# A change to a kernel

A Trainium2 kernel in raw Bass. Each change is traced through the code before it is run; then its result is given, and at the end why.

## The inputs

From the reference program:

~~~python
D_MODEL = 1024
BATCH = 1
SEQ = 512
DEPTH = 1
D_CONV = D_MODEL
CONV_K = 3
HEAD_DIM = 64
N_HEADS = D_MODEL // HEAD_DIM
N_KV_HEADS = 4
GROUP = N_HEADS // N_KV_HEADS
D_ATTN = N_HEADS * HEAD_DIM
D_KV = N_KV_HEADS * HEAD_DIM
WINDOW = 128
BLOCK = 128
ROPE_THETA = 10000.0
D_FF = 2816
N_MOD = 9
EPS = 1e-6
ADA_INIT = 0.5
NEG_INF = -1e30
IN_SPLITS = [D_CONV, D_CONV, D_CONV, D_ATTN, D_KV, D_KV, D_MODEL, D_MODEL]
IN_OFFSETS = [int(o) for o in np.cumsum(IN_SPLITS)[:-1]]
D_IN = int(sum(IN_SPLITS))
MIX_WIDTH = D_MODEL
NSA_WIDTH = MIX_WIDTH // 2
NSA_HEAD_DIM = 64
NSA_HEADS = NSA_WIDTH // NSA_HEAD_DIM
NSA_KV_HEADS = 2
NSA_GROUP = NSA_HEADS // NSA_KV_HEADS
NSA_KV_WIDTH = NSA_KV_HEADS * NSA_HEAD_DIM
CMP_STRIDE = 16
CMP_BLOCK = 2 * CMP_STRIDE
CMP_HIDDEN = 4 * NSA_HEAD_DIM
SEL_BLOCK = 64
N_SELECT = 16
WINDOW_2 = 512
Q_BLOCK = 128
FORCED_SCORE = 1.0e4
MLSTM_WIDTH = MIX_WIDTH - NSA_WIDTH
MLSTM_HEADS = 4
MLSTM_V_DIM = MLSTM_WIDTH // MLSTM_HEADS
def setup_inputs(seed=0):
    out = dict(first_inputs(seed))
    for name, value in second_inputs(seed + 1).items():
        if name != "x":
            out[name + "_2"] = value
    return out
def setup_inputs(seed=0):
    import zlib
    import numpy as np
    out = dict(_drawn_inputs(seed))
    spreads = {}
    factors = {'g_ffn1': 4.738,
     'sinks': 8.0,
     'g_ffn2': 4.909,
     'cmp_pos_k_2': 52.788,
     'cmp_pos_v_2': 7.582,
     'conv_b_2': 6.631,
     'mlstm_norm_2': 3.897,
     'mix_norm_post_2': 3.607,
     'xattn_norm_pre_2': 4.443,
     'mem_norm_2': 2.742,
     'xattn_norm_post_2': 13.285,
     'ffn_norm_pre_2': 11.202,
     'ffn_norm_post_2': 22.535}
    for name, (base, spread) in spreads.items():
        noise = np.random.default_rng([zlib.crc32(name.encode()), seed]).standard_normal(out[name].shape)
        drawn = base * np.exp(spread * noise) if base else spread * noise
        out[name] = __import__('jax').numpy.asarray(drawn.astype(out[name].dtype))
    for name, factor in factors.items():
        out[name] = (out[name] * factor).astype(out[name].dtype)
    return out
~~~

## The kernel

This version passes the check below. Parts that the changes do not touch are left out, as marked.

~~~python
from contextlib import ExitStack
import numpy as np
import concourse.bass as bass
from concourse import mybir
F32 = mybir.dt.float32
F32R = mybir.dt.float32r
ALU = mybir.AluOpType
ACT = mybir.ActivationFunctionType
AX = mybir.AxisListType.X
P = 128
S = 512
D = 1024
DT = D // P
NT = S // P
# ... lines 15 to 74 left out
def build(nc, ten):
    ctx = ExitStack()
    with ctx:
# ... lines 78 to 100 left out
        zeros = sb("zeros", [P, 256])
        c_act = sb("c_act", [P, DT])
        ones = sb("ones", [P, P])
# ... lines 104 to 111 left out
        square_pair = sb("square", [P, 2, S])
        square = [square_pair[:, k, :] for k in range(2)]
        sumsq = sb("sumsq", [P, S])
# ... lines 115 to 120 left out
        ps = ctx.enter_context(nc.psum_tensor("ps", [P, 8, S], F32))
# ... lines 122 to 162 left out
        with ExitStack() as s:
# ... lines 164 to 172 left out
            aT = sumsq[:].rearrange("p (i n) -> p i n", n=P)
# ... lines 174 to 191 left out
            with ExitStack() as t:
# ... lines 193 to 195 left out
                square4 = [*square, *normed]
# ... lines 197 to 213 left out
        scratch = nc.dram_tensor("bias_rows", (8, P, NDIST), F32, kind="Internal").ap()
# ... lines 215 to 234 left out
        sq_ready, sumsq_step = sem("sq_ready"), sem("sumsq_step")
# ... lines 236 to 244 left out
        relb_ready, brow_sum, brow_copied = sem("relb_ready"), sem("brow_sum"), sem("brow_copied")
# ... lines 246 to 285 left out
        items += [("cross", h, pair, 0) for h in range(4) for pair in range(2)]
# ... lines 287 to 343 left out
        def _(sp):
# ... lines 345 to 374 left out
            sp.wait_ge(brow_copied, 8)
# ... lines 376 to 407 left out
        def _(pe):
            norms, halves = [0], [0]
            def mm(out, lhsT, rhs, start=True, stop=True):
                return nc.tensor.matmul(out, lhsT, rhs, start=start, stop=stop)
# ... lines 412 to 432 left out
            def last_block(b, hi, lo, tiles=DT, offset=0, begin=None):
# ... lines 434 to 436 left out
                for u in range(2):
                    cut = slice(u * P, u * P + P)
                    out = ps[:, 2 * k + u, :]
                    for t in range(tiles):
                        if u == 1 and t == tiles - 2:
                            (begin or begin_stats)()
# ... lines 443 to 461 left out
            def keep_warm(n):
                for _ in range(n):
                    mm(ps[:, 6, 0:P], ones[:], zeros[:, 0:P])
            def add_columns(src, blocks=NT, stop=False):
                for i in range(blocks):
                    last = mm(ps[:, 4, i:i + 1], src[:, i * P:i * P + P], ones[:, 0:1], False,
                              stop and i == blocks - 1)
                return last
            def begin_stats(blocks=NT):
                mm(ps[:, 4, 0:blocks], zeros[:, 0:P], ones[:, 0:blocks], True, False)
                pe.wait_ge(sumsq_step, 5 * (norms[0] + 1))
                add_columns(sumsq, blocks)
            def begin_stats_alone():
                nn = norms[0]
                mm(ps[:, 4, 0:NT], zeros[:, 0:P], ones[:, 0:NT], True, False)
                for t in range(6):
                    pe.wait_ge(sq_ready, DT * nn + t + 1)
                    last = add_columns(square[t % 2] if t else sumsq)
                    if t:
                        last.then_inc(sumsq_step, 1)
            def end_sums(blocks=NT):
                nn = norms[0]
                pe.wait_ge(sq_ready, DT * nn + DT - 1)
                add_columns(square[0], blocks)
                pe.wait_ge(sq_ready, DT * nn + DT)
                add_columns(square[1], blocks, stop=True).then_inc(ms_ready, 1)
# ... lines 488 to 493 left out
            def stats(blocks=NT, begun=False):
                if not begun:
                    begin_stats(blocks)
# ... lines 497 to 499 left out
            def begin_two_stats():
                mm(ps[:, 4, 0:2 * NT], zeros[:, 0:P], ones[:, 0:2 * NT], True, False)
                pe.wait_ge(sumsq_step, 5 * (norms[0] + 1))
                add_columns(sumsq)
                pe.wait_ge(gsum_step, 5)
                for i in range(NT):
                    mm(ps[:, 4, NT + i:NT + i + 1], gsum[:, i * P:i * P + P], ones[:, 0:1], False, False)
            def two_stats():
                nn = norms[0]
                for e in range(2):
                    pe.wait_ge(sq_ready, DT * nn + DT - 1 + e)
                    for i in range(NT):
                        last = mm(ps[:, 4, i:2 * NT:NT], square[e][:, i * P:i * P + P], gfinal2[:, e, :],
# ... lines 513 to 521 left out
            def ada_columns(g):
                pe.wait_ge(ada_step, DT * (g + 1))
                for j in range(DT):
                    last = mm(ps[:, 7, g * DT + j:g * DT + j + 1], ada_acc[g % 2][:, j * P:j * P + P],
                              ones[:, 0:1])
# ... lines 527 to 613 left out
                        else:
                            i = 2 * n + a
                            cut = slice(i * P, i * P + P)
                            for e in range(2):
                                t = 2 * j + e
                                last = mm3(out, qx_hi[:, t, cut], qx_lo[:, t, cut], mn_hi[:, t, :],
                                           mn_lo[:, t, :], e == 0, e == 1)
                    last.then_inc(scores_ready, 1)
                def turn(g):
                    pe.wait_ge(probs_ready, g + 1)
                    if g > g0:
                        pe.wait_ge(pt_ready, g)
                    for a in range(2):
                        for k, w in key_tiles(g):
                            last = nc.tensor.transpose(turned_to(g, w, k + P)[:, a, k:],
                                                       sc(g)[:, a, k:k + w], ident)
                    last.then_inc(turned, 1)
                def product(g):
                    ph, j, n, br = items[g]
                    pe.wait_ge(pt_ready, g + 1)
                    if ph == "cross":
                        if n == 0 and j >= 2:
                            pe.wait_ge(out_lo, outs_before[g] - 2)
                        for a in range(2):
                            m = (2 * n + a) * P
                            for e in range(2):
                                for i in range(2):
                                    f = j * 256 + e * P
                                    last = mm(ps[:, sums_bank(g) + e, m:m + P], vx[:, i, f:f + P],
                                              pt(g)[:, a, i * P:i * P + P], i == 0, i == 1)
                        last.then_inc(pv_done, 1)
                        return
                    if n == 0 and br == 0 and ph == "sparse":
                        pe.wait_ge(out_lo, outs_before[g])
                    elif n == 0 and br == 0 and j >= 2:
                        pe.wait_ge(out_lo, outs_before[g] - 1)
                    tiles = key_tiles(g)
                    for i, (k, w) in enumerate(tiles):
                        for a in range(2):
                            out = ps[64 * a:64 * a + 64, sums_bank(g), n * P:n * P + P]
                            if ph == "local":
                                f = (j // 4) * P + 64 * a
                                v = v1[:, (n - 1 if n else 0) + i, f:f + 64]
                                start, stop = i == 0, i == len(tiles) - 1
                            elif br == 0:
                                v = vcmp[0:w, 64 * a:64 * a + 64]
                                start, stop = True, False
                            else:
                                f = (br - 1) * P + 64 * a
                                v = vv[:, i, f:f + 64]
                                start, stop = False, br == 2 and i == len(tiles) - 1
                            last = mm(out, v, pt(g)[0:w, a, k:k + P], start, stop)
                    last.then_inc(pv_done, 1)
                scores(g0)
                for r in first_parts(g0):
                    part(r)
                if items[g0][0] == "sparse":
                    pe.wait_ge(block_used, used(AT["nqb"]))
                if items[g0][0] == "local":
                    pe.wait_ge(block_used, used(AT["v"]))
                scores(g0 + 1)
                scores(g0 + 2)
                for g in range(g0, g1):
                    if g + 3 < g1:
                        scores(g + 3)
                    parts = fill_parts(g) if fill is not None else []
                    for r in parts:
                        part(r)
                    if parts:
                        turn(g)
                    if g > g0:
                        product(g - 1)
                    if not parts:
                        turn(g)
                product(g1 - 1)
            for k in range(START):
                pe.wait_ge(filled, 1)
                mm(ps[:, 6, k:k + 1], ones[:], ones[:, 0:1]).then_inc(block_done, 1)
            pe.wait_ge(sel_in, 32)
            pe.wait_ge(relb_ready, 1)
# ... lines 694 to 712 stand in the diff
                last = mm(ps[:, 5, i * P:i * P + P], rinv[:, i:i + 1].to_broadcast([P, P]), ident)
            last.then_inc(rstd_ready, 1)
            norms[0] += 1
            keep_warm(4 * WARM)
            ada_columns(1)
            keep_warm(5 * WARM)
            ffn(0, AT["ffn1"], 0)
            act = [(act_hi, act_lo)] * 2
            stats(begun=True)
            with pe.Fori(0, 6) as i:
                for k in range(2):
                    block_fm(AT["conv"] // 2 + i, k, act, (act_ready, 8))
            mix = [(act_hi, act_lo), (hid_hi, hid_lo)]
            with pe.Fori(0, 4) as i:
                for k in range(2):
                    block_fm(AT["zconv"] // 2 + i, k, mix, (hid_ready, FT))
            def rotate(r, k):
                pe.wait_ge(unrot_ready, r + 1)
                pe.wait_ge(consts_in, 16)
                if r:
                    pe.wait_ge(rope_done, r)
                for u in range(2):
                    last = mm(ps[:, 4 + u, :], const("rot"), unrot[k][:, u, :])
                last.then_inc(rot_sum, 1)
            for r in range(5):
                b = AT["q"] + r
                block_fm(b // 2, b % 2, act)
                if r:
                    rotate(r - 1, (b - 1) % 2)
            block_tm(AT["v"] // 2, 1, act_hi, act_lo, between=lambda: rotate(4, 0))
            pe.wait_ge(qk_lo, 5)
            attention(0, L1, AT["za"])
            pe.wait_ge(out_lo, outs_before[L1])
            with pe.Fori(0, 2) as i:
                for k in range(2):
                    block_fm(AT["attnproj"] // 2 + i, k, [(hid_hi, hid_lo)] * 2)
            for q in range(3):
                block_fm(AT["out1"] // 2 + q // 2, q % 2, act, (act_ready, 16))
            last_block(AT["out1"] + 3, act_hi, act_lo)
            stats(begun=True)
            ffn(1, AT["ffn2"], 24, begin=begin_two_stats)
            two_stats()
            block_fm(AT["kvc"] // 2, 0, act, (act_ready, 32))
            pe.wait_ge(split_lo, AT["misc"] + 1)
            pe.wait_ge(block_used, used(AT["misc"]) - START)
            for t in range(DT):
                mm(ps[:, 2, :], w_hi[1][:, t, 0:P], act_hi[:, t, :], t == 0, False)
                mm(ps[:, 2, :], w_hi[1][:, t, 0:P], act_lo[:, t, :], False, False)
                last = mm(ps[:, 2, :], w_lo[1][:, t, 0:P], act_hi[:, t, :], False, t == DT - 1)
            last.then_inc(block_done, 1)
            def shift_forget():
                pe.wait_ge(block_used, used(AT["misc"]))
                mm(ps[0:P - FROW, 6, :], ident[:, FROW:P], irow[:]).then_inc(mp.sem, mp.one("shift"))
            block_tm(AT["vv"] // 2, 0, act_hi, act_lo, between=shift_forget)
            wait(ca, "gsig")
            wait(md, "nabs")
            for i in range(NT):
                last = nc.tensor.transpose(ps[:, 6, i * P:i * P + P], gsig[:, i * P:i * P + P], ident)
            last.then_inc(cp.sem, cp.one("gateT"))
            pe.wait_ge(block_used, used(AT["kvc"]))
            for u in range(2):
                last = mm(ps[:, 4 + u, :], const("swap"), kvc[:, u, :])
            last.then_inc(cp.sem, cp.one("swap"))
            block_fm(AT["kk"] // 2, 1, act)
            wait(md, "a")
            for i in range(NT):
                last = nc.tensor.transpose(ps[:, 7, i * P:i * P + P], irow[:, i * P:i * P + P], ident)
            last.then_inc(mp.sem, mp.one("aT"))
            block_fm(AT["nqa"] // 2, 0, act)
            block_fm(AT["mq"] // 2, 1, act)
            def compress(e):
                wait(cd, f"lo{e}")
                for half in range(2):
                    b = CMP[2 * e + half]
                    pe.wait_ge(split_lo, b + 1)
                    for t in range(DT):
                        j, k = 8 * half + t, b % 2
                        out = ps[0:62, 4 + e, 0:256]
                        mm(out, cb_hi[e][:, j, :], w_hi[k][:, t, :], j == 0, False)
                        mm(out, cb_lo[e][:, j, :], w_hi[k][:, t, :], False, False)
# ... lines 793 to 843 left out
            def maximum(h, bank):
                row = slice(32 * h, 32 * h + 1)
                mm(ps[:, bank, :], ones[row, :], frow[row, :]).then_inc(mp.sem, mp.one(f"max{h}"))
            def sum_squares(h):
                wait(ma, f"square{h}")
                mm(ps[32 * h:32 * h + 32, 2, :], ones[:, 0:32], square4[h]) \
# ... lines 850 to 855 left out
            for s in steps8:
# ... lines 857 to 865 left out
                for c in (2 * s, 2 * s + 1):
                    h, kb, e = mlstm_item(c)
                    mm(ps[32 * h:32 * h + 32, 7, kb * P:S], ones[:, 0:32], wt[c % 4][:, kb * P:S],
# ... lines 869 to 922 left out
            for q in range(8):
# ... lines 924 to 930 left out
                if q == 3:
                    begin_stats()
# ... lines 933 to 949 left out
        def _(act):
# ... lines 951 to 968 left out
            def squares(t, src, n=S):
                nn = norms[0]
                if t == 0:
                    if nn:
                        act.wait_ge(ms_ready, nn)
                    fn(sumsq[:, 0:n], src, ACT.Square).then_inc(sq_ready, 1)
                    norms[0] += 1
                    return
                nn -= 1
                if t == DT - 2:
                    fn(warm[:], eps[:, 0:1], ACT.Sqrt)
                if t >= 3 or nn:
                    act.wait_ge(sumsq_step, 5 * nn + max(0, t - 2))
                fn(square[t % 2][:, 0:n], src, ACT.Square).then_inc(sq_ready, 1)
# ... lines 983 to 1012 left out
                        fn(silu[k][:], ps[:, 2 * k, :], ACT.Silu).then_inc(silu_ready, 1)
                    peeled = int(second_split and third == 0)
                    for k in range(2 * peeled):
                        step(0, k)
                    with act.Fori(peeled, n // 2) as i:
                        for k in range(2):
                            step(i, k)
                    s += n // 2
                    if third < 2:
                        with act.Fori(0, 2) as i:
                            for k in range(2):
                                hi(s + i + k, 1 - k)
                    else:
                        residual_squares(2 * s, source, gained=gained)
            def residual_squares(b0, source, gained=False):
                for q in range(4):
                    b = b0 + q
                    hi_next(b)
                    if q == 3:
                        count["half"] += 1
                        act.wait_ge(half_used, count["half"])
                        squares(6, source[:, 6, :])
                    act.wait_ge(block_used, used(b))
                    for t in (2 * q, 2 * q + 1):
                        if t != 6:
                            squares(t, source[:, t, :])
                        if gained:
                            gained_squares(t, source[:, t, :])
            def attention(g0, g1, fill=None):
                def exps(g):
                    act.wait_ge(negmax_ready, g + 1)
                    nk = nkeys(g)
                    for a in range(2):
                        last = fn(sc(g)[:, a, 0:nk], sc(g)[:, a, 0:nk], ACT.Exp,
                                  bias=nmx[g % 3][:, a:a + 1], accum_out=den[g % 3][:, a:a + 1])
                    if items[g][0] == "local":
                        last = fn(sinke[g % 3][:], sinkd[g % 3][:], ACT.Exp)
                    last.then_inc(exp_done, 1)
                def copy(g):
                    act.wait_ge(turned, g + 1)
                    if g - g0 >= 2:
                        act.wait_ge(pv_done, g - 1)
                    rows, width = min(nkeys(g), P), P * len(key_tiles(g))
                    fn(pt(g)[0:rows, :, 0:width], turned_to(g, rows, width)).then_inc(pt_ready, 1)
                def outs(g):
                    target = {"local": hid_hi, "sparse": nq_hi, "cross": act_hi}[items[g][0]]
                    for t, bank in out_tiles(g):
                        act.wait_ge(pv_done, g + 1)
                        fn(target[:, t, :], ps[:, bank, :]).then_inc(out_hi, 1)
                def hi_quarter(r):
                    m, quarter = divmod(r, 8)
                    if quarter < 4:
                        p, k = divmod(fill + m + 1, 2)
                        if quarter == 0:
                            act.wait_ge(raw_in[k], 16 * (p + 1))
                            act.wait_ge(block_done, 2 * p + k + 1)
                        cut = slice(2 * quarter, 2 * quarter + 2)
                        last = fn(w_hi[k][:, cut, :], raw[k][:, cut, :])
                        if quarter == 3:
                            last.then_inc(split_hi, 1)
                exps(g0)
                for r in first_parts(g0):
                    hi_quarter(r)
                for g in range(g0, g1):
                    if g + 1 < g1:
                        exps(g + 1)
                    copy(g)
                    if g > g0:
                        outs(g - 1)
                    if fill is not None:
                        for r in fill_parts(g):
                            hi_quarter(r)
                    if items[g] == ("sparse", 2, 3, 0):
                        act.wait_ge(block_used, used(AT["mo"] + 1))
                        fn(mo[:], mo[:], ACT.Sigmoid).then_inc(ca.sem, ca.one("mo"))
                outs(g1 - 1)
            act.dma_start(cols[:], ten["cols"]).then_inc(cols_in, 16)
            act.dma_start(selector[0:33, :], ten["selector"]).then_inc(sel_in, 16)
            act.wait_ge(cols_in, 16)
            fn(c_act[:], col("c", 0, DT), ACT.Silu).then_inc(c_ready, 1)
# ... lines 1093 to 1113 stand in the diff
                half = slice(4 * u, 4 * u + 4)
                fn(w_hi[0][:, half, :], raw[0][:, half, :]).then_inc(split_hi if u else first_hi, 1)
            def second_hi(t):
                if t == 0:
                    act.wait_ge(raw_in[1], 16)
                if t < 4:
                    pair = slice(2 * t, 2 * t + 2)
                    fn(w_hi[1][:, pair, :], raw[1][:, pair, :]).then_inc(split_hi if t == 3 else second_quarter, 1)
            act.wait_ge(mods_ready, 1)
            prenorm(mods[:, 0:8], after=second_hi)
            ffn(AT["ffn1"], x, second_split=True)
            take_root()
            act.wait_ge(mods_ready, 2)
            prenorm(mods[:, 24:32])
            for i in range(4):
                for u in range(2):
                    b = AT["conv"] + 3 * i + u
                    hi_next(b)
                    act.wait_ge(block_done, done(b))
                    fn(cgate[u][:], ps[:, 2 * (b % 2), :]).then_inc(cgate_ready, 1)
                hi_next(b + 1)
            with act.Fori(0, 4) as i:
                for k in range(2):
                    hi(AT["zconv"] // 2 + i + k, 1 - k)
                    act.wait_ge(block_done, 2 * i + AT["zconv"] + k + START + 1)
                    fn(sig[k][:], ps[:, 2 * k, :], ACT.Sigmoid).then_inc(sig_ready, 1)
            def rotated_high(r):
                act.wait_ge(rope_done, r + 1)
                source = q1[:, 2 * r:2 * r + 2, :] if r < 4 else q1[:, 0:2, :]
                target = hid_hi[:, 2 * r:2 * r + 2, :] if r < 4 else k1_hi[:]
                fn(target, source).then_inc(qk_hi, 1)
            for r in range(5):
                b = AT["q"] + r
                hi_next(b)
                act.wait_ge(block_done, done(b))
                if r == 0:
                    act.wait_ge(block_used, used(b - 1))
                if r >= 2:
                    act.wait_ge(rot_sum, r - 1)
                fn(unrot[b % 2][:], ps[:, 2 * (b % 2):2 * (b % 2) + 2, :],
                   scale=HD ** -0.5 if r < 4 else 1.0).then_inc(unrot_ready, 1)
                if r:
                    rotated_high(r - 1)
            hi_next(AT["v"])
            rotated_high(4)
            attention(0, L1, AT["za"])
            count["half"] += 4
            hi_next(AT["attnproj"])
            act.wait_ge(block_used, used(AT["attnproj"] - 1))
            fn(q1[:], q1[:], ACT.Sigmoid).then_inc(sig_ready, 1)
            def merged_high(q):
                act.wait_ge(merged_ready, q + 1)
                for t in (2 * q, 2 * q + 1):
                    fn(act_hi[:, t, :], y[:, t, :]).then_inc(merged_hi, 1)
            for q in range(1, 4):
                hi_next(AT["attnproj"] + q)
                merged_high(q - 1)
            merged_high(3)
            residual_squares(AT["out1"], x)
            take_root()
            prenorm(mods[:, 48:56])
            ffn(AT["ffn2"], x, gained=True)
            act.wait_ge(twosum_ready, 1)
            fn(root[:], twosum[:], ACT.Sqrt, scale=1.0 / D).then_inc(root_ready, 1)
            prenorm()
            hi_next(AT["kvc"])
            hi_next(AT["misc"])
            hi_next(AT["vv"])
            act.wait_ge(block_used, used(AT["misc"]))
            fn(gsig[:], irow[:], ACT.Sigmoid).then_inc(ca.sem, ca.one("gsig"))
            wait(md, "nabs")
            fn(square[1], square[0], ACT.Exp).then_inc(ma.sem, ma.one("exp"))
            wait(ma, "exp")
            fn(square[0], square[1], ACT.Ln, bias=ones[:, 0:1]).then_inc(ma.sem, ma.one("ln"))
            hi_next(AT["kk"])
            wait(cp, "gateT")
            fn(gT[:], ps[:, 6, :].rearrange("p (i n) -> p i n", n=P)).then_inc(ca.sem, ca.one("gT"))
            wait(cp, "swap")
            fn(kvs[:], ps[:, 4:6, :]).then_inc(ca.sem, ca.one("kvs"))
            act.wait_ge(block_done, done(AT["kk"]))
# ... lines 1194 to 1241 left out
            def head_square(h):
                wait(mp, f"value{12 + h if h >= 2 else 6 + h}")
                fn(square4[h], ps[:, 6 - 3 * (h % 2), :], ACT.Square) \
                    .then_inc(ma.sem, ma.one(f"square{h}"))
# ... lines 1246 to 1253 left out
                    wait(md, f"diag{h}")
                    if c >= 4:
                        wait(mp, f"value{c - 4}")
                    a = aT[:, kb, 32 * h:32 * h + 1]
                    last = fn(wt[c % 4][:, t0:t0 + P], diag[h][:, t0:t0 + P], ACT.Exp, bias=a)
                    if kb < NT - 1:
                        last = fn(wt[c % 4][:, t0 + P:S], nmax[h][:, t0 + P:S], ACT.Exp, bias=a)
                    last.then_inc(ma.sem, ma.one(f"w{c}"))
                if s in (1, 2):
                    negated(s + 1, 2)
                if s == 2:
                    wait(ma, "nmax3")
                if s == 4:
                    head_square(0)
                    head_square(1)
                if s == 5:
                    hi_next(AT["out2"])
            fn(warm[:], eps[:, 0:1], ACT.Sqrt)
            head_square(2)
            head_square(3)
            wait(mp, "rowsT")
            rows4 = ps[:, 4, :].rearrange("p (i n) -> p i n", n=P)[:, :, 0:P:32]
            fn(rootT[:], rows4, ACT.Sqrt).then_inc(ma.sem, ma.one("root"))
            for h in heads4:
                wait(md, f"m{h}")
                fn(act_hi[:, 4 + h, :], num[:, h, :]).then_inc(ma.sem, ma.one(f"hi{h}"))
            act.wait_ge(act_ready, 44)
            act.dma_start(mt[:], ten["mem"]).then_inc(mem_in, 16)
            act.wait_ge(mem_in, 16)
            for t in range(DT):
                squares(t, mt[:, t, :], MEM)
            hi_next(AT["out2"] + 1)
            take_root(MEM // P)
            def memory_high(t):
                act.wait_ge(normed_ready, count["normed"] + 1)
                fn(mn_hi[:, t, :], mem32[t % 2][:]).then_inc(mem_hi, 1)
                count["normed"] += 1
            act.wait_ge(block_used, used(AT["out2"]))
            squares(0, y[:, 0, :])
            squares(1, y[:, 1, :])
            for q in (1, 2):
                hi_next(AT["out2"] + q + 1)
                act.wait_ge(block_used, used(AT["out2"] + q))
                for t in (2 * q, 2 * q + 1):
                    squares(t, y[:, t, :])
                for t in range(4 * q - 4, 4 * q):
                    memory_high(t)
            count["half"] += 1
            act.wait_ge(half_used, count["half"])
            squares(6, y[:, 6, :])
            act.wait_ge(block_used, used(AT["out2"] + 3))
            squares(7, y[:, 7, :])
            hi_next(AT["memk"])
            take_root()
            for q in range(1, 8):
                hi_next(AT["memk"] + q)
                for t in ((), range(4), range(4, 6), range(6, 8))[q] if q < 4 else ():
                    act.wait_ge(x_ready, DT + t + 1)
                    squares(t, x[:, t, :])
                if q == 4:
                    take_root()
                if q >= 5:
                    prenorm(first=2 * q - 10, end=2 * q - 8)
            prenorm(first=6)
            for q in range(4):
                hi_next(AT["xq"] + q)
                pair = slice(2 * q, 2 * q + 2)
                fn(mn_hi[:, pair, :], kx[:, pair, :]).then_inc(qk_hi, 1)
                act.wait_ge(block_done, done(AT["xq"] + q))
                fn(qx_hi[:, pair, :], ps[:, 2 * (q % 2):2 * (q % 2) + 2, :],
                   scale=MEM ** -0.5).then_inc(qk_hi, 1)
            attention(L2, L3)
            residual_squares(AT["xo"], y)
            take_root()
            for t in range(DT):
                act.wait_ge(x_ready, 2 * DT + t + 1)
                squares(t, x[:, t, :])
            take_root()
            prenorm()
            ffn(AT["ffn3"], y)
# ... lines 1334 to 1340 stand in the diff
                nc.gpsimd.tensor_tensor(sumsq[:], sumsq[:], square[t % 2][:], ALU.add).then_inc(sumsq_step, 1)
            for t in range(4):
                pool.wait_ge(split_hi if t == 3 else second_quarter, 2 if t == 3 else t + 1)
                pair = slice(2 * t, 2 * t + 2)
                if t == 3:
                    pool.wait_ge(split_lo, 1)
                ins = nc.gpsimd.tensor_tensor(w_lo[1][:, pair, :], raw[1][:, pair, :],
                                              w_hi[1][:, pair, :].bitcast(F32), ALU.subtract)
                if t == 3:
                    ins.then_inc(split_lo, 1)
            def sum_square(t):
                pool.wait_ge(sq_ready, DT * XPRE_NORM + t + 1)
                if t > 1:
                    pool.wait_ge(sumsq_step, 5 * XPRE_NORM + t - 1)
                nc.gpsimd.tensor_tensor(sumsq[:], sumsq[:], square[t % 2][:], ALU.add).then_inc(sumsq_step, 1)
            def residual(t):
                pool.wait_ge(scaled_ready, t + 1)
                nc.gpsimd.tensor_tensor(x[:, t, :], x[:, t, :], normed[t % 2], ALU.add).then_inc(x_ready, 1)
            for t in range(4):
                residual(t)
            sum_square(1)
            sum_square(2)
            for t in (4, 5):
                residual(t)
            sum_square(3)
            sum_square(4)
            for t in (6, 7):
                residual(t)
            sum_square(5)
        @block.vector
        def _(dve):
            norms = [0]
            count = {"step": 0, "act32": 0, "silu": 0, "half": 0}
            v = nc.vector
            def wait(steps, name):
                dve.wait_ge(steps.sem, steps.at(name))
            def link(ins):
                ins.then_inc(v_step, 1)
                count["step"] += 1
                dve.wait_ge(v_step, count["step"])
            def lo(p, k):
                dve.wait_ge(split_hi, 2 * p + k + 1)
                if isinstance(p, int) and 2 * p + k == AT["misc"]:
                    for half in range(2):
                        last = v.tensor_tensor(gate_target(w_lo[k], half), gate_columns(raw[k], half),
                                               gate_target(w_hi[k], half).bitcast(F32), ALU.subtract)
                    last.then_inc(split_lo, 1)
                    return
                v.tensor_tensor(w_lo[k][:], raw[k][:], w_hi[k][:].bitcast(F32),
                                ALU.subtract).then_inc(split_lo, 1)
            def lo_next(b):
                if b + 1 < NB:
                    lo((b + 1) // 2, (b + 1) % 2)
            def banks(b):
                return ps[:, 2 * (b % 2):2 * (b % 2) + 2, :]
            def add_squares(t, n=S):
                nn = norms[0]
                if t in (0, DT - 2, DT - 1):
                    return
                dve.wait_ge(sq_ready, DT * nn + t + 1)
                if t > 1:
                    dve.wait_ge(sumsq_step, 5 * nn + t - 1)
                v.tensor_tensor(sumsq[:, 0:n], sumsq[:, 0:n], square[t % 2][:, 0:n],
                                ALU.add).then_inc(sumsq_step, 1)
            def add_gained(t):
                if t in (0, DT - 2, DT - 1):
                    return
                dve.wait_ge(gsq_ready, t + 1)
                if t > 1:
                    dve.wait_ge(gsum_step, t - 1)
                v.tensor_tensor(gsum[:], gsum[:], gsquare[t % 2][:], ALU.add).then_inc(gsum_step, 1)
            def invert_root(blocks=NT):
                norms[0] += 1
                dve.wait_ge(root_ready, norms[0])
                v.reciprocal(rinv[:, 0:blocks], root[:, 0:blocks]).then_inc(rinv_ready, 1)
            def invert(blocks=NT):
                invert_root(blocks)
                dve.wait_ge(rstd_ready, norms[0])
            def prenorm_pair(gain, first):
                for t in range(first, first + 2):
# ... lines 1421 to 1626 left out
            def attention(g0, g1, fill=None, take_half=None):
                def bias(g):
# ... lines 1629 to 1633 left out
                    for a in range(2):
# ... lines 1635 to 1640 left out
                        else:
                            add = zeros[:, 0:nk]
# ... lines 1643 to 1717 left out
            v.memset(ones[:], 1.0)
            v.memset(zeros[:], 0.0)
# ... lines 1720 to 1724 left out
            for h in range(8):
                rows = slice(64 * (h % 2), 64 * (h % 2) + 33)
                last = v.tensor_scalar(relb[rows, h, :], ones[rows, :], rel[rows, h:h + 1], None,
# ... lines 1728 to 1805 left out
            def rotated_low(r):
                dve.wait_ge(qk_hi, r + 1)
                if r < 4:
                    pair = slice(2 * r, 2 * r + 2)
                    v.tensor_tensor(hid_lo[:, pair, :], q1[:, pair, :], hid_hi[:, pair, :].bitcast(F32),
# ... lines 1811 to 1902 left out
            v.scalar_tensor_tensor(out=square[0], in0=frow[:], scalar=-1.0, in1=frow[:],
# ... lines 1904 to 1908 left out
            v.scalar_tensor_tensor(out=frow[:], in0=frow[:], scalar=0.0, in1=square[0],
                                   op0=ALU.min, op1=ALU.subtract).then_inc(md.sem, md.one("lf"))
            wait(md, "lf")
            v.tensor_tensor_scan(square[1], frow[:], frow[:], 0.0, ALU.add, ALU.min) \
# ... lines 1913 to 1915 left out
            v.tensor_tensor(irow[:], irow[:], square[1], ALU.subtract) \
# ... lines 1917 to 1965 left out
            v.scalar_tensor_tensor(out=irow[:], in0=frow[:], scalar=-1.0, in1=square[1],
# ... lines 1967 to 2010 left out
            def head_sum(h):
                wait(ma, f"square{h}")
# ... lines 2013 to 2115 left out
            for q in range(4):
                b = AT["xq"] + q
                lo_next(b)
                pair = slice(2 * q, 2 * q + 2)
                dve.wait_ge(qk_hi, 8 + 2 * q + 1)
                v.tensor_tensor(mn_lo[:, pair, :], kx[:, pair, :], mn_hi[:, pair, :].bitcast(F32),
                                ALU.subtract).then_inc(qk_lo, 1)
                dve.wait_ge(qk_hi, 8 + 2 * q + 2)
                v.scalar_tensor_tensor(out=qx_lo[:, pair, :], in0=banks(b), scalar=MEM ** -0.5,
                                       in1=qx_hi[:, pair, :].bitcast(F32), op0=ALU.mult,
# ... lines 2126 to 2145 left out
def tiles(w):
    rows, n = w.shape
    out = np.zeros((P, DT, n), w.dtype)
    out[:, :rows // P] = w.reshape(rows // P, P, n).transpose(1, 0, 2)
    return out
def weight_blocks(a):
# ... lines 2152 to 2184 left out
    misc = np.zeros((D, 2 * P), nq.dtype)
# ... lines 2186 to 2209 left out
def columns(a):
    out = np.zeros((P, NCOL), np.float32)
# ... lines 2212 to 2228 left out
def constants():
    out = np.zeros((P, NCONST), np.float32)
# ... lines 2231 to 2234 left out
    rot = np.zeros((P, P))
# ... lines 2236 to 2251 left out
def bias_selector():
# ... lines 2253 to 2259 left out
    out = np.zeros((33, NDIST), np.float32)
# ... lines 2261 to 2287 left out
~~~

## The check

Each version is built for the chip and then run in the instruction-level simulator with its race detector on. The run must end, and the outputs must be finite and agree with the reference within bounds. A version can fail by a data race, a semaphore race, a deadlock, NaN or inf, wrong values, a read of memory that it has not written, or a refusal by the build. The simulator fills memory that was never written with NaN and refuses most reads of bytes that still belong to an earlier tile.

## Change 1, to the kernel above

~~~diff
--- before.py
+++ after.py
@@ -694,19 +694,25 @@
             for pair in range(4):
                 if pair >= 2:
                     pe.wait_ge(brow_copied, 2 * pair - 2)
-                k = 4 * (pair % 2)
+                k = 4 - 4 * (pair % 2)
                 for first, end in ((0, S), (S, NDIST)):
                     for u in range(2):
                         rows = slice(64 * u, 64 * u + 33)
                         last = mm(ps[:, k + 2 * u + first // S, 0:end - first],
                                   relb[rows, 2 * pair + u, :], selector[rows, first:end])
                 last.then_inc(brow_sum, 1)
-            pe.wait_ge(brow_copied, 8)
-            begin_stats()
+            pe.wait_ge(brow_copied, 6)
+            mm(ps[:, 4, 0:NT], zeros[:, 0:P], ones[:, 0:NT], True, False)
+            pe.wait_ge(sumsq_step, 2)
+            add_columns(sumsq)
+            for t in range(3, DT - 2):
+                pe.wait_ge(sq_ready, t + 1)
+                add_columns(square[t % 2]).then_inc(sumsq_step, 1)
             pe.wait_ge(sq_ready, DT)
             add_columns(square[0])
             add_columns(square[1], stop=True).then_inc(ms_ready, 1)
             ada_columns(0)
+            pe.wait_ge(brow_copied, 8)
             pe.wait_ge(ident_in, 16)
             pe.wait_ge(rinv_ready, 1)
             for i in range(NT):
@@ -1093,21 +1099,20 @@
             def bias_rows(pair):
                 act.wait_ge(brow_sum, pair + 1)
                 for u in range(2):
-                    k = 4 * (pair % 2) + 2 * u
+                    k = 4 - 4 * (pair % 2) + 2 * u
                     fn(biasrow[2 * pair + u][:], ps[:, k:k + 2, :].rearrange("p a n -> p (a n)")[:, 0:NDIST]) \
                         .then_inc(brow_copied, 1)
+            bias_rows(0)
             act.wait_ge(x_in, 16)
-            for t in range(3):
+            squares(0, x[:, 0, :])
+            squares(1, x[:, 1, :])
+            bias_rows(1)
+            squares(2, x[:, 2, :])
+            bias_rows(2)
+            squares(3, x[:, 3, :])
+            bias_rows(3)
+            for t in range(4, DT):
                 squares(t, x[:, t, :])
-            bias_rows(0)
-            squares(3, x[:, 3, :])
-            bias_rows(1)
-            squares(4, x[:, 4, :])
-            bias_rows(2)
-            squares(5, x[:, 5, :])
-            bias_rows(3)
-            squares(6, x[:, 6, :])
-            squares(7, x[:, 7, :])
             take_root()
             act.wait_ge(raw_in[0], 16)
             for u in range(2):
@@ -1334,7 +1339,7 @@
             take_root()
         @block.gpsimd
         def _(pool):
-            for t in range(1, DT - 2):
+            for t in range(1, 3):
                 pool.wait_ge(sq_ready, t + 1)
                 if t > 1:
                     pool.wait_ge(sumsq_step, t - 1)
~~~

### Trace

1. The diff, in order.
- PE bias loop: `k = 4 - 4 * (pair % 2)` swaps the bank halves, so pairs 0 and 2 take banks 4-7 and pairs 1 and 3 take banks 0-3.
- PE statistics: the wait on `brow_copied` falls from 8 to 6. `begin_stats()` is replaced by a zeroing matmul into `ps[:, 4, 0:NT]`, a wait `sumsq_step` 2, `add_columns(sumsq)`, and a loop t = 3..5 over `square[t % 2]` that increments `sumsq_step`.
- PE, after `ada_columns(0)`: a new `pe.wait_ge(brow_copied, 8)`.
- ACT `bias_rows`: the same bank swap on the reading side.
- ACT order: bias 0, x_in, squares 0 and 1, bias 1, square 2, bias 2, square 3, bias 3, squares 4..7.
- Pool: the adds into `sumsq` shrink from t = 1..5 to t = 1, 2.

2. Do writer and reader agree on banks? Pair 0: k = 4. PE writes `k + 2 * u + first // S`, which is banks 4, 6 and then 5, 7. ACT reads `ps[:, k:k + 2, :]` with k = 4 + 2u, so banks 4-5 and 6-7. Pair 1: PE writes 0, 2, 1, 3 and ACT reads 0-1 and 2-3. Pair 3 matches pair 1 and pair 2 matches pair 0. The flattened read takes 0:NDIST, and the two matmuls cover 0:S and S:NDIST. Every value read has been written.

3. Is bank reuse guarded? Pair 2 waits for `brow_copied` 2, which is both copies of pair 0, the previous user of banks 4-7. Pair 3 waits for 4, the copies of pair 1. ACT alone increments `brow_copied`, in its own order, so the counts name those copies. Before the loop, the START matmuls write columns of bank 6 with `then_inc(block_done, 1)`. Pair 0 now overwrites bank 6 with start=True. Both writes are from PE, and the Trainium skill (PSUM page) states that matmuls start and complete in program order. The printed code reads nothing from bank 6 in between. The u = 0 and u = 1 matmuls sit on different row groups but always in different banks, so the row-tile collision does not arise between them.

4. Is the wait of 6 enough for the zeroing matmul in bank 4? The last bias user of banks 4-7 is pair 2, whose copies bring the count to 5 and 6. At 6, banks 4-7 are free. Pair 3 may still be in the middle of being copied, but from banks 0-3. `ada_columns(0)` writes bank 7, also released at 6. The next PE write is bank 5 for `rinv`, then bank 6 for `keep_warm`, both after the new wait for 8. Banks 0-3 are next touched by `ffn`, also after 8. A collision of ACT reading pair 3 with PE writing banks 4 or 7 needs a shared bank, and there is none.

5. Sum content. `squares(0)` writes `sumsq`; Pool adds t = 1 and t = 2 and brings `sumsq_step` to 2. PE waits for 2 and then reads `sumsq`, which holds tiles 0, 1 and 2. PE then adds t = 3 from `square[1]` at `sq_ready` 4, t = 4 from `square[0]` at 5, t = 5 from `square[1]` at 6. At `sq_ready` 8 it adds `square[0]` (tile 6) and `square[1]` (tile 7). Eight tiles, each once. The zeroing matmul has start True over columns 0:4, and every `add_columns` passes start False, so they accumulate. Bank 4 gets no other start matmul before `ms_ready`: ada is in bank 7 and issued afterwards.

6. Square buffers: may ACT overwrite one before its reader is done? ACT waits for `5 * nn + max(0, t - 2)` with nn = 0 when t >= 3.
- t = 3 writes `square[1]`, last read by Pool at t = 1; it waits for 1, Pool's first increment.
- t = 4 writes `square[0]`, last read by Pool at t = 2; it waits for 2.
- t = 5 writes `square[1]`, last read by PE for t = 3; it waits for 3, PE's first increment, attached to the last of the four matmuls.
- t = 6 waits for 4 and t = 7 for 5, PE's reads of tiles 4 and 5.
`squares(2)` has no wait, and `square[0]` has no earlier reader in this norm, because tile 0 goes to `sumsq`. This closes.

7. Can `sumsq_step` be met by different increments, now that two engines raise it? Pool gives 1 and 2; the second add waits for 1. PE waits for 2 before its first increment, so values 3, 4, 5 can only come from PE and 1, 2 only from Pool. The total after the first norm is still 5, so later waits such as `5 * (norms[0] + 1)` and `5 * nn + t - 1` keep their base. Increments of the next norm need `sq_ready` past 8, and its `squares(0)` waits for `ms_ready` 1, which comes after all five. No mixture is possible.

8. `sumsq` reuse: PE reads it after step 2 and nothing changes it further in this norm. The next `squares(0)` waits for `ms_ready`, incremented by PE's last matmul of the sum; matmuls complete in order, so the earlier reads are over. Pool no longer writes after t = 2. Its following block, the low halves of `w_lo[1]`, waits on `second_quarter` and `split_hi`, and used no order given by the removed adds: it touches `raw[1]`, `w_hi[1]` and `w_lo[1]` only.

9. Deadlock? ACT now opens with `bias_rows(0)`, waiting for `brow_sum` 1. PE needs `filled`, `sel_in` 32 and `relb_ready`. ACT issues its selector DMA and `c_ready` before the new call. The printed DVE lines build `ones`, `zeros`, then `relb` from `rel`; lines 1720 to 1724 are left out. Pair 1 has no copy wait, so `brow_sum` 2 follows; pair 2 needs copy 2, from ACT's first call. ACT bias 1 needs `brow_sum` 2, bias 2 needs 3, bias 3 needs 4, and PE's pair 3 needs copy 4, from bias 1. PE then needs 6, from bias 2, before anything ACT waits on from PE. ACT `squares(3)` needs only Pool's step 1. After bias 3, squares 4 needs Pool's 2, squares 5 needs PE's 3, which needs `sq_ready` 4, already given by square 3. Squares 6 needs PE's 4 from `sq_ready` 5; squares 7 needs 5 from `sq_ready` 6. The chain advances with no cycle.

10. Earlier `biasrow` writes: ACT now writes `biasrow[0]` before `x_in` and the first squares. The declaration of `biasrow` is left out, so an alias cannot be tested; nothing printed shows one. The store on SP still waits for `brow_copied` 8, the full set. `ones` and `zeros` are ready on PE through `filled` and `relb_ready`, awaited before the new matmuls.

11. Operands: the new matmuls use the shapes and fp32 buffers of `begin_stats_alone`: 128 x 128 stationary, `ones[:, 0:1]` moving, output one column of PSUM. All are legal for PE. `norms[0]` on PE is still 0 here and is raised once later, as before.

12. Weighing. No step leaves a fault. The riskiest new access is PE's read of `square[1]` for tile 3 against ACT's overwrite at tile 5; it is closed by `act.wait_ge(sumsq_step, 5 * nn + max(0, t - 2))` together with PE's own `then_inc(sumsq_step, 1)`. The second is the early write to banks 4 and 7, closed by `brow_copied` 6 with the swapped halves. The forecast is that the version passes.

Verdict before the run: it passes the check (chance of passing: 94 in 100).

### Result

The version passed the check. It also gave the right result on a Trainium2 chip.

## Why change 1 passed

A near version failed with a data race:

~~~text
PsumBankConflict: PSUM bank conflict (core 0): Activation READ(ps) and the earlier PE WRITE(ps) both use PSUM bank 4, partitions 0-31, and nothing orders them: the earlier instruction is PE instruction #19 and engine Activation is only synchronized with PE instructions through #18.
Prior Instruction I-269 :  PE Matmult out=[dt.float32@ps_set+2048:[[4096, 128], [1, 4]]] in=[dt.float32@ones_set:[[128, 128], [1, 4]], dt.float32@zeros_set:[[256, 128], [1, 128]]] start_tensor_calc=True stop_tensor_calc=False tile_size=(128, 128) tile_position=(0, 0) 
[cut]
~~~

From that version to this one:

~~~diff
--- before.py
+++ after.py
@@ -695,5 +695,5 @@
                 if pair >= 2:
                     pe.wait_ge(brow_copied, 2 * pair - 2)
-                k = 4 * (pair % 2)
+                k = 4 - 4 * (pair % 2)
                 for first, end in ((0, S), (S, NDIST)):
                     for u in range(2):
@@ -702,4 +702,5 @@
                                   relb[rows, 2 * pair + u, :], selector[rows, first:end])
                 last.then_inc(brow_sum, 1)
+            pe.wait_ge(brow_copied, 6)
             mm(ps[:, 4, 0:NT], zeros[:, 0:P], ones[:, 0:NT], True, False)
             pe.wait_ge(sumsq_step, 2)
@@ -712,4 +713,5 @@
             add_columns(square[1], stop=True).then_inc(ms_ready, 1)
             ada_columns(0)
+            pe.wait_ge(brow_copied, 8)
             pe.wait_ge(ident_in, 16)
             pe.wait_ge(rinv_ready, 1)
@@ -1098,5 +1100,5 @@
                 act.wait_ge(brow_sum, pair + 1)
                 for u in range(2):
-                    k = 4 * (pair % 2) + 2 * u
+                    k = 4 - 4 * (pair % 2) + 2 * u
                     fn(biasrow[2 * pair + u][:], ps[:, k:k + 2, :].rearrange("p a n -> p (a n)")[:, 0:NDIST]) \
                         .then_inc(brow_copied, 1)
~~~

The easiest place to break is bank 4, which serves the bias rows and then the statistics. PE zeroes it with `mm(ps[:, 4, 0:NT], zeros[:, 0:P], ones[:, 0:NT], True, False)`. With `k = 4 - 4 * (pair % 2)`, pairs 0 and 2 use banks 4-7 and pairs 1 and 3 use banks 0-3. ACT's copy in `bias_rows` uses the same formula. The last bias reader of bank 4 is therefore pair 2, whose two copies bring `brow_copied` to 5 and 6. `pe.wait_ge(brow_copied, 6)` holds PE until both are done, while pair 3 may still be copied from banks 0-3.

The near version had `k = 4 * (pair % 2)`, so pair 3 lay in banks 4-7, and no `brow_copied` wait stood before the zeroing matmul. PE's last such wait was 4, the copies of pairs 0 and 1. The message names PE's write of four columns at offset 2048, with `ones` and `zeros`, as instruction #19, against an ACT read of bank 4. ACT was synchronized only through #18, likely pair 3's last matmul; the reader is likely pair 3's u = 0 copy, of banks 4-5. The message requires an order between the two engines. The Trainium skill's PSUM page gives the chip's rule: two engines must not access one bank and quadrant at the same time.

Swap and wait belong together: the swap alone would leave pair 2's copy unordered against the zeroing (not run).

The trace in hindsight. The forecast was right. Step 4 decided it, with the bank map of step 2: `brow_copied` 6 covers pair 2, and pair 3 is in banks 0-3. Steps 5 to 7 recount correctly: eight tiles once each, Pool giving 1 and 2, PE giving 3 to 5.

Step 11 is false where it says the new matmuls have "`ones[:, 0:1]` moving, output one column of PSUM": the zeroing matmul takes `ones[:, 0:NT]` and writes four columns, as the near message's `[1, 4]` shows.

Step 10 rested on left-out lines, the declaration of `biasrow` and SP's store; the simulator pass found no fault there. The chip run gave the right result separately.

To carry over. When a PSUM bank moves from a copied-out product to a new accumulation earlier than before, find the last copy that reads that bank under the new bank map, and check that the writer waits for that copy's count before its zeroing matmul.
